# A change to a kernel

A Trainium2 kernel in raw Bass. Each change is traced through the code before it is run; then its result is given, and at the end why.

## The inputs

From the reference program:

~~~python
D_MODEL = 1024
BATCH = 1
SEQ = 1024
DEPTH = 2
HEAD_DIM = 64
N_HEADS_A = 8
N_HEADS_B = 8
W_A = N_HEADS_A * HEAD_DIM
W_B = N_HEADS_B * HEAD_DIM
DILATED_PAIRS = ((128, 1), (512, 4), (2048, 16))
DSW_BLOCK = 64
GRID_W = 64
NA_ROWS = 8
NA_COLS = 16
NA_COL_BLOCK = 16
NA_COL_REGION = NA_COL_BLOCK + NA_COLS
N_HEADS_C = D_MODEL // (2 * HEAD_DIM)
DIFF_BLOCK = 128
D_FF = -(-8 * D_MODEL // (3 * 256)) * 256
RMS_EPS = 1e-6
SUBLN_EPS = 1e-5
kernel_name = "hybrid_dilated_natten_diffattn_encoder"
_drawn_inputs = setup_inputs
def setup_inputs(seed: int = 0) -> dict:
    key = jax.random.key(seed)
    ks = jax.random.split(key, 24)
    f32 = jnp.float32
    def w(k, shape, fan_in):
        return jax.random.normal(k, shape, f32) * fan_in ** -0.5
    def gain(k, n):
        return 1.0 + 0.02 * jax.random.normal(k, (n,), f32)
    D = D_MODEL
    WC = N_HEADS_C * 2 * HEAD_DIM
    return {
        "x": jax.random.normal(ks[0], (BATCH, SEQ, D), f32),
        "a0_norm": gain(ks[1], D),
        "a0_w_in": w(ks[2], (D, 3 * W_A + 3 * W_B), D),
        "a0_w_out": w(ks[3], (W_A + W_B, D), W_A + W_B),
        "a0_rpb": 0.1 * jax.random.normal(ks[4], (N_HEADS_B, 2 * NA_ROWS - 1, 2 * NA_COLS - 1), f32),
        "f0_norm": gain(ks[5], D),
        "f0_w_gate": w(ks[6], (D, D_FF), D),
        "f0_w_up": w(ks[7], (D, D_FF), D),
        "f0_w_down": w(ks[8], (D_FF, D), D_FF),
        "a1_norm": gain(ks[9], D),
        "a1_w_qkv": w(ks[10], (D, 3 * WC), D),
        "a1_w_out": w(ks[11], (WC, D), WC),
        "a1_lam_q1": 0.1 * jax.random.normal(ks[12], (HEAD_DIM,), f32),
        "a1_lam_k1": 0.1 * jax.random.normal(ks[13], (HEAD_DIM,), f32),
        "a1_lam_q2": 0.1 * jax.random.normal(ks[14], (HEAD_DIM,), f32),
        "a1_lam_k2": 0.1 * jax.random.normal(ks[15], (HEAD_DIM,), f32),
        "a1_subln": gain(ks[16], 2 * HEAD_DIM),
        "f1_norm": gain(ks[17], D),
        "f1_w_gate": w(ks[18], (D, D_FF), D),
        "f1_w_up": w(ks[19], (D, D_FF), D),
        "f1_w_down": w(ks[20], (D_FF, D), D_FF),
        "final_norm": gain(ks[21], D),
    }
def setup_inputs(seed=0):
    import zlib
    import numpy as np
    out = dict(_drawn_inputs(seed))
    spreads = {}
    factors = {'a0_norm': 5.161,
     'a0_rpb': 4.173,
     'f0_norm': 2.894,
     'a1_norm': 3.099,
     'a1_lam_q2': 200.0,
     'a1_subln': 26.054,
     'f1_norm': 14.59,
     'final_norm': 20.719}
    for name, (base, spread) in spreads.items():
        noise = np.random.default_rng([zlib.crc32(name.encode()), seed]).standard_normal(out[name].shape)
        drawn = base * np.exp(spread * noise) if base else spread * noise
        out[name] = __import__('jax').numpy.asarray(drawn.astype(out[name].dtype))
    for name, factor in factors.items():
        out[name] = (out[name] * factor).astype(out[name].dtype)
    return out
~~~

## The kernel

This version passes the check below. Parts that the changes do not touch are left out, as marked.

~~~python
import math
import numpy as np
import concourse.bass as bass
from concourse import mybir
D = 1024
T = 1024
KC = D // 128
DH = 64
F = 2816
FT = F // 128
NP = 8
NQ = T // 128
# ... lines 13 to 15 left out
GRID, ROWS, COLS = 64, 8, 16
# ... lines 17 to 19 left out
TAB_B = (EDGE_ROWS + MID_ROWS) * GRID
BAND, NCLS = 64, 4
TAB_N = 3 * 256
TAB_A = TAB_N + 3 * 128
PROJ = 3 * NP
FG = FT // 2
# ... lines 26 to 47 left out
def bias_start(kind, n, near=True):
# ... lines 49 to 52 left out
    first = 2 * key_tiles("B", n)[0] - 2 * n
# ... lines 54 to 56 left out
def build(nc, x_in, wstrips, wdown, gains, subln, lams, ali_a, ali_c, tab_b, out):
# ... lines 58 to 66 left out
    GAIN = sb("GAIN", [128, 5, KC])
# ... lines 68 to 75 left out
    CN = sb("CN", [128, 2, 2, NQ])
# ... lines 77 to 93 left out
    KS = sb("KS", [128, 2, 2, T], f32r)
    QS = sb("QS", [128, 2, T], f32r)
# ... lines 96 to 114 left out
    SM = sb("SM", [128, 3, 2, 2, 2, NQ])
# ... lines 116 to 120 left out
    YE = sb("YE", [128, 2, T])
# ... lines 122 to 165 left out
    Y = sb("Y", [128, KC, T])
# ... lines 167 to 177 left out
    PS = nc.alloc_psum_tensor("PS", [128, 8, 512], f32)
    S_BANK, T_BANK, PV_BANK, FILL_BANK = (0, 2), 4, 6, 7
# ... lines 180 to 183 left out
    def kind_of(P):
        return "A" if P < 4 else "B" if P < 8 else "C"
    def e_tile(kind, m, n, P=0):
        if P == 7 and n % 2:
            return EK[:, m, :]
        return (EC1 if m else EC0)[:, n % 2, :] if kind == "C" else (E1 if m else E0)
    def bias_tile(kind, par):
        return BIASC[:, par, :] if kind == "C" else (BIAS1 if par else BIAS0)
# ... lines 192 to 197 stand in the diff
    def place_of(P, k):
        return LATE_ORDER[k] if late(P) else (k - 2) % 6 if P == 0 else k
    def strip_idx(P, k):
        return strip_of(P, P // 8) + ((k - 2) % 6 // 2 if late(P) or P == 0 else k // 2)
    def slot_of(P, k):
        return (1 if k >= 4 else 0) if late(P) else strip_idx(P, k) % 2
    def batches(P):
        return 5 if kind_of(P) == "A" else 2
    def v_before(P):
        return 5 * min(P, 4) + 2 * max(0, P - 4)
    def v_tiles(P, b):
        par = P % 2
        if kind_of(P) == "A":
            n_tiles = {0: VS[:, par, 0:3, :], 2: VS[:, par, 3:7, :], 4: VS[:, par, 7:8, :]}
            return n_tiles[b] if b % 2 == 0 else VC[:, par, b // 2:NQ:2, :]
        return (VSC if P >= 8 else VS)[:, par, 4 * b:4 * b + 4, :]
    def v_columns(P, b):
        if kind_of(P) != "A":
            return [VFLAT[:, 512 * b + 128 * j:512 * b + 128 * j + 128] for j in range(4)]
# ... lines 217 to 223 stand in the diff
        return v_before(P + 1) + [0, 0, 2, 2, 4, 4, 5, 5][n]
    def f(ap):
        return ap.bitcast(f32)
    S = {}
    for name in ("ones_ready ident_ready gains_full small_full consts_ready lam_ready acc_zeroed "
                 "raw_full0 raw_full1 w_hi w_lo "
# ... lines 230 to 233 left out
                 "fill_done fill_evac kq_hi kq_lo tv_done vhi_done vlo_done "
# ... lines 235 to 242 left out
        S[name] = nc.alloc_semaphore(name)
# ... lines 244 to 263 left out
    def half(h):
# ... lines 265 to 317 left out
    def turned_v(P, n):
# ... lines 319 to 322 left out
        if late(P):
            first, second = {0: ([], [0]), 1: ([1], [])}.get(n, ([], []))
            return [(P, b) for b in first], [(P, b) for b in second]
        first, second = {1: ([0], [1]), 3: ([2], [3]), 5: ([4], [])}.get(n, ([], []))
# ... lines 327 to 331 left out
    def at_slots(P, n, m, kind, half):
# ... lines 333 to 336 left out
        src = banks(T_BANK, 2)[:, 0:128 * nk].rearrange("p (k q) -> p k q", k=nk)
        if nk == 4:
            src = PS[:, T_BANK + m, :].rearrange("p (k q) -> p k q", k=4)
# ... lines 340 to 356 left out
    def sync_program(e):
# ... lines 358 to 362 left out
        def load_x(src):
            for c in range(4):
                e.dma_start(X[:, 2 * c:2 * c + 2, :], src[:, 2 * c:2 * c + 2, :]).then_inc(S[f"x_full{c}"], 16)
        def bias(P, par, kind):
# ... lines 367 to 369 left out
            else:
                src, w = (ali_a[P], TAB_A) if kind == "A" else (tab_b[P - 4], TAB_B)
                e.dma_start(bias_tile(kind, par)[:, :, 0:w], src).then_inc(S[f"bias_full{par}"], 16)
# ... lines 373 to 391 left out
        def merge_first(P):
            e.wait_ge(S["pv_done"], 2 + unit(3, NQ - 1, 1, "A") + 1)
# ... lines 394 to 446 left out
        def out_projection(o):
# ... lines 448 to 471 left out
            e.wait_ge(S["t_done"], t_count(8 * o + 7, NQ - 1, 1 - o, kind_of(8 * o + 7)))
# ... lines 473 to 531 left out
        def load_first(i):
            a, b = X_PIECES[i]
            e.dma_start(X[:, a:b, half(0)], x_in[:, a:b, half(0)]).then_inc(S[f"xa_full{i}"], 16)
# ... lines 535 to 540 left out
        for c in range(4):
            e.dma_start(X[:, 2 * c:2 * c + 2, half(1)],
                        x_in[:, 2 * c:2 * c + 2, half(1)]).then_inc(S[f"x_full{c}"], 16)
# ... lines 544 to 549 left out
        for i in range(2 * KC):
# ... lines 551 to 553 left out
            e.dma_start(x_dram[:, i % KC, half(i // KC)], X[:, i % KC, half(i // KC)]).then_inc(S["x_saved"], 16)
# ... lines 555 to 558 left out
        for h in range(2):
            for k in STORED:
# ... lines 561 to 564 left out
                e.dma_start(out[:, k, half(h)], X[:, k, half(h)]).then_inc(S["out_full"], 16)
        e.wait_ge(S["out_full"], 32 * KC)
    def pool_program(e):
        e.memset(ONES[:, :], 1.0).then_inc(S["ones_ready"], 1)
        e.memset(IDENT[:, :], 0.0).then_inc(S["ident_ready"], 1)
        e.memset(EPS[:, 0:1], RMS_EPS).then_inc(S["ones_ready"], 1)
        e.memset(EPS[:, 1:2], SUBLN_EPS).then_inc(S["ones_ready"], 1)
        e.wait_ge(S["ident_ready"], 1)
        e.affine_select(out=IDENT[:, :], in_=IDENT[:, :], compare_op=ALU.not_equal, fill=1.0, base=0,
# ... lines 574 to 583 stand in the diff
            e.tensor_tensor(CW[:, 0], CE[:, 0], near[:, 1], ALU.mult).then_inc(S["cw_done"], 1)
            e.tensor_tensor(CW[:, 1], CE[:, 1], far[:, 1], ALU.mult).then_inc(S["cw_done"], 1)
            e.wait_ge(S["cw_done"], 3 * P + 2)
            e.tensor_tensor(CL[:, :], CW[:, 0], CW[:, 1], ALU.add).then_inc(S["cw_done"], 1)
        def merge_start(P):
            w = T // 4
            e.wait_ge(S["mgy_full"], 16 * (P + 1))
# ... lines 591 to 594 left out
        def merge_rest(P):
# ... lines 596 to 598 left out
            for r in range(NCLS):
                z = MZ[:, w * r:w * r + w]
                e.tensor_tensor(z, z, MA[:, r:T:NCLS], ALU.mult).then_inc(S["mg_done"], 1)
            for r in range(NCLS):
                e.wait_ge(S["mg_done"], 12 * P + 5 + r)
                y = MY[:, r:T:NCLS]
                e.tensor_tensor(y, y, MZ[:, w * r:w * r + w], ALU.add).then_inc(S["mg_done"], 1)
        def attention(layer):
# ... lines 607 to 609 left out
            for P in range(P0, P0 + 8):
# ... lines 611 to 620 left out
                if P % 8 == 7:
                    continue
# ... lines 623 to 640 left out
    def act_program(e):
        def w_split(w, slot, layer, used=None):
            if used:
                e.wait_ge(S[used[0]], used[1])
            for x in range(2):
                e.wait_ge(S[f"raw_full{x}"], raws_strip(w, layer))
                e.activation(WS[:, 2 * slot + x, 0, :], WR[:, x, :], ACT.Copy).then_inc(S["w_hi"], 1)
        def prep_chunk(N, j, b):
            e.wait_ge(S["sadd"], 8 * NORM[N] + j)
            e.activation(SQO[:, b, :], X[:, j, :], ACT.Square).then_inc(S["sq_done"], 1)
            e.activation(FH[:, :, j, :], X[:, j, :].rearrange("p (h q) -> p h q", h=2), ACT.Copy,
                         scale=GAIN[:, N, bass.ds(j, 1)]).then_inc(S["xhi_done"], 1)
        def first_norm():
            def high(j, h):
# ... lines 655 to 658 left out
                e.activation(HH[:, j, half(h)], X[:, j, half(h)], ACT.Copy,
                             scale=GAIN[:, 0, j:j + 1]).then_inc(S["phi_done"], 1)
            def square(j):
                e.activation(SQP[:, j, :], X[:, j, :], ACT.Square).then_inc(S["psq_done"], 1)
            def w_high(w, x):
                e.wait_ge(S[f"raw_full{x}"], raws_strip(w, 0))
                e.activation(WS[:, 2 * w + x, 0, :], WR[:, x, :], ACT.Copy).then_inc(S["w_hi"], 1)
# ... lines 666 to 674 left out
            for j in range(KC):
                high(j, 1)
# ... lines 677 to 684 left out
            e.activation(RT[:, 0, :], PS[:, SSQ_BANK, 0:NQ], ACT.Sqrt, scale=1.0 / D,
# ... lines 686 to 688 left out
            e.activation(RSTD[:, :], banks(SSQ_BANK, 2), ACT.Copy).then_inc(S["prstd_done"], 1)
        def root(N):
            e.wait_ge(S["ssq_done"], NORM[N] + 1)
            e.activation(RT[:, 0, :], PS[:, SSQ_BANK, 0:NQ], ACT.Sqrt, scale=1.0 / D,
                         bias=EPS[:, 0:1]).then_inc(S["sqrt_done"], 1)
        def rstd(N):
            e.wait_ge(S["spread_done"], NORM[N] + 1)
            e.activation(RSTD[:, :], banks(SSQ_BANK, 2), ACT.Copy).then_inc(S["rstd_done"], 1)
        def prep_half(n, i):
# ... lines 698 to 701 left out
            e.activation(SQE[:, j % 2, half(h)], X[:, j, half(h)], ACT.Square).then_inc(S["hsq_done"], 1)
            if n == 0:
                e.activation(HH[:, j, half(h)], X[:, j, half(h)], ACT.Copy,
                             scale=GAIN[:, 2, j:j + 1]).then_inc(S["hhi_done"], 1)
            elif j in SELF_SCALED:
                e.wait_ge(S["hsq_done"], 16 * n + i + 1)
                e.activation(X[:, j, half(h)], X[:, j, half(h)], ACT.Copy,
                             scale=GAIN[:, 4, j:j + 1]).then_inc(S["xg_done"], 1)
        def root_half(n, h):
            e.wait_ge(S["hsum_done"], 8 * n + 4 * h + 4)
            e.activation(RT[:, 0, 4 * h:4 * h + 4], PS[:, h, 4 * h:4 * h + 4], ACT.Sqrt, scale=1.0 / D,
                         bias=EPS[:, 0:1]).then_inc(S["hsqrt_done"], 1)
        def rstd_half(n, h):
            e.wait_ge(S["hspread_done"], 2 * n + h + 1)
            e.activation(RSTD[:, half(h)], PS[:, spread_to(n, h), :], ACT.Copy).then_inc(S["hrstd_done"], 1)
        def exp(P, n, m, kind):
            k0, nk = key_tiles(kind, n)
            e.wait_ge(S["ttr_done"], 1 + 16 * P + 2 * n + m + 1)
            turned = t_count(P, n, m if kind != "C" else 0, kind) - (4 if P == 7 and n > 1 else 2)
            if P == 7 and n == 1:
                e.wait_ge(S["qk_done"], 8 * P)
            if turned > 0:
                e.wait_ge(S["t_done"], turned)
            if kind == "A":
                for s in range(2):
                    c = slice(256 * s, 256 * s + 256)
                    last = e.activation(e_tile(kind, m, n)[:, c], PS[:, 2 * (n % 2) + m, c], ACT.Exp, scale=-1.0,
                                        bias=SM[:, P % 3, s, 0, m, n:n + 1], accum_out=SM[:, P % 3, s, 1, m, n:n + 1])
                last.then_inc(S["exp_done"], 1)
                return
            total = LS[:, P % 2, m, n:n + 1] if kind != "C" else ST[:, n % 2, 3:4] if m else L0[:, P - 8, n:n + 1]
            e.activation(e_tile(kind, m, n, P)[:, 0:128 * nk], banks(S_BANK[m], 2)[:, 0:128 * nk], ACT.Exp, scale=-1.0,
                         bias=ST[:, n % 2, m:m + 1], accum_out=total).then_inc(S["exp_done"], 1)
        def kq_high(P, k):
# ... lines 736 to 744 stand in the diff
            k = v.shape[1]
            src = PS[:, PV_BANK, 0:128 * k]
            if kind_of(P) == "C":
                dst, src = v[:, :, 0:128], src.rearrange("p (k d) -> p k d", k=k)
            else:
                dst = v.rearrange("p k (m s d) -> p k m s d", m=2, s=2)[:, :, :, 0, :]
                src = src.rearrange("p (k m d) -> p k m d", k=k, m=2)
            e.activation(dst, src, ACT.Copy).then_inc(S["vhi_done"], 1)
        def hi(P, n, m, kind):
            e.wait_ge(S["t_done"], t_count(P, n, m, kind))
            e.wait_ge(S["pv_done"], unit(P, n, m, kind) + 1)
            dst, src = at_slots(P, n, m, kind, 0)
            e.activation(dst, src, ACT.Copy).then_inc(S["hi_done"], 1)
        def stats_out(P):
# ... lines 759 to 764 left out
            e.activation(CT[:, a:b, :], PS[0:32, PV_BANK, 128 * a:128 * b].rearrange("p (s q) -> p s q", q=128),
                         ACT.Copy).then_inc(S["st_copy"], 1)
# ... lines 767 to 773 left out
        def rows_out(P):
# ... lines 775 to 781 left out
            e.activation(CT[rows, 0, :], PS[rows, PV_BANK, 0:128], ACT.Copy).then_inc(S["rows_copied"], 1)
# ... lines 783 to 785 left out
        def weights_exp(P):
# ... lines 787 to 789 left out
            e.activation(CE[:, :, :], CD[:, :, :], ACT.Exp).then_inc(S["ce_done"], 1)
        def y_copy(P, n, m, kind):
            u, w = unit(P, n, m, kind), 512 if kind == "A" else 256
            e.wait_ge(S["pv_done"], u + 3)
            e.wait_ge(S[f"y_out{m}"], 1 + 64 * P + 16 * (n // 2 if P < 7 else 0))
            e.activation(YS[0:64, m, 0:w], PS[64:128, pv_bank(P, n, m), 0:w], ACT.Copy).then_inc(S["y_copy"], 1)
        def y_keep(P, n):
# ... lines 797 to 801 left out
            e.activation(to, PS[:, PV_BANK, 0:256], ACT.Copy).then_inc(S["y_done"], 1)
# ... lines 803 to 826 left out
        def y_high(o, k):
# ... lines 828 to 835 left out
            src = YE[:, k, :] if o == 0 and k < 2 else Y[:, k, :]
            e.activation(HH[:, k, :], src, ACT.Copy).then_inc(S["yhi_done"], 1)
        def begin(layer):
# ... lines 839 to 848 left out
            if layer == 0:
                e.wait_ge(S["lam_ready"], 2)
                e.activation(NEGLAM[:, 0:2], NEGLAM[:, 2:4], ACT.Exp).then_inc(S["lam_ready"], 1)
            for m in range(2):
                exp(P0, 0, m, kind)
        def attention_mixed():
            begin(0)
            for P, n, after, last, more in order(0):
                kind, w = kind_of(P), strip_of(P, 0)
                first, second = turned_v(P, n)
# ... lines 859 to 904 left out
        def attention_diff():
            begin(1)
            for P, n, after, last, more in order(1):
                w = strip_of(P, 1)
                first, second = turned_v(P, n)
                for v in rounded(P, n):
                    kq_high(*v)
                if not after:
                    y_root(0, KC - 1)
                    e.wait_ge(S["rt_turned"], 1)
                    e.activation(RH[0:64, :], PS[0:64, FILL_BANK, 128:256], ACT.Copy).then_inc(S["rt_high"], 1)
# ... lines 916 to 934 left out
        def out_projection(o):
            N = 2 * o + 1
            def w_half(w, slot, x):
                e.wait_ge(S[f"raw_full{x}"], raws_strip(w, o))
                e.activation(WS[:, 2 * slot + x, 0, :], WR[:, x, :], ACT.Copy).then_inc(S["w_hi"], 1)
# ... lines 940 to 962 left out
        def ffn(n):
            N = 2 * n + 1
            def high(slot, src):
                e.activation(WS[:, slot, 0, :], src, ACT.Copy).then_inc(S["w_hi"], 1)
# ... lines 967 to 975 left out
            def copy(g, at, bank, to):
                e.wait_ge(S["product_done"], products(n, g, at))
                e.activation(to, PS[:, bank, :], ACT.Copy).then_inc(S["copied"], 1)
            def silu(g, k, src, dst):
                e.wait_ge(S["gate_scaled"], N_SILU * n + 2 + 4 * (g - 1) + k + 1)
                e.activation(dst, src, ACT.Silu).then_inc(S["silu_done"], 1)
            def a_high_first(ff):
                e.wait_ge(S["tlo_done"], 4 * n + 4)
                e.wait_ge(S["prod_done"], N_SILU * n + 1 + ff)
                e.activation(AH[:, ff, :], SIL0[:, ff, :], ACT.Copy).then_inc(S["ahi_done"], 1)
            def a_high(g):
                e.wait_ge(S["d_done"], units(n, g - 2, 15))
                e.wait_ge(S["prod_done"], N_SILU * n + 2 + 4 * (g - 1))
                for ff in range(2):
                    e.activation(AH[:, ff, :], SIL[:, ff, :], ACT.Copy).then_inc(S["ahi_done"], 1)
            def a_block(g, k, ff, h):
                e.wait_ge(S["prod_done"], N_SILU * n + 2 + 4 * (g - 1) + k + 1)
                c = slice(512 * h, 512 * h + 512)
                e.activation(AH[:, ff, c], SIL[:, ff, c], ACT.Copy).then_inc(S["ahi_done"], 1)
            def scaled_chunk(c):
# ... lines 996 to 1000 left out
                for r in range(2):
                    k = c + 4 * r
                    e.activation(gx[:, 2 * r:2 * r + 2, :].rearrange("p a b -> p (a b)"), X[:, k, :], ACT.Copy,
                                 scale=GAIN[:, N, k:k + 1]).then_inc(S["gx_done"], 1)
            def t_high(c):
                e.wait_ge(S["tsum_done"], 16 * n + 4 * c + 4)
                e.activation(TH[:, c], (GXB if c % 2 else GXA)[:, :, :], ACT.Copy).then_inc(S["thi_done"], 1)
# ... lines 1008 to 1143 left out
    def dve_program(e):
        def w_split(w, slot):
            for x in range(2):
                e.wait_ge(S["w_hi"], 2 * w + x + 1)
                e.tensor_tensor(WS[:, 2 * slot + x, 1, :], WR[:, x, :], f(WS[:, 2 * slot + x, 0, :]),
                                ALU.subtract).then_inc(S["w_lo"], 1)
# ... lines 1150 to 1153 left out
        def prep_chunk(N, j, b):
# ... lines 1155 to 1159 left out
            e.scalar_tensor_tensor(out=FL[:, :, j, :], in0=X[:, j, :].rearrange("p (h q) -> p h q", h=2),
                                   scalar=GAIN[:, N, bass.ds(j, 1)], in1=f(FH[:, :, j, :]), op0=ALU.mult,
                                   op1=ALU.subtract).then_inc(S["xlo_done"], 1)
        def first_norm():
            def low(j, h):
                e.wait_ge(S["phi_done"], 8 * h + j + 1)
                e.scalar_tensor_tensor(out=HL[:, j, half(h)], in0=X[:, j, half(h)], scalar=GAIN[:, 0, j:j + 1],
                                       in1=f(HH[:, j, half(h)]), op0=ALU.mult,
                                       op1=ALU.subtract).then_inc(S["plo_done"], 1)
            def w_low(w, x):
                e.wait_ge(S["w_hi"], 2 * w + x + 1)
                e.tensor_tensor(WS[:, 2 * w + x, 1, :], WR[:, x, :], f(WS[:, 2 * w + x, 0, :]),
                                ALU.subtract).then_inc(S["w_lo"], 1)
# ... lines 1173 to 1197 left out
        def add_half(n, q):
# ... lines 1199 to 1202 left out
            e.tensor_tensor(ACCE[:, half(q % 2)], SQE[:, 0, half(h)], SQE[:, 1, half(h)], ALU.add).then_inc(S["hadd"], 1)
        def low_half(j, h):
            e.wait_ge(S["hhi_done"], 8 * h + j + 1)
            e.scalar_tensor_tensor(out=HL[:, j, half(h)], in0=X[:, j, half(h)], scalar=GAIN[:, 2, j:j + 1],
                                   in1=f(HH[:, j, half(h)]), op0=ALU.mult, op1=ALU.subtract).then_inc(S["hlo_done"], 1)
# ... lines 1208 to 1210 left out
        def scaled_half(k, h):
            e.wait_ge(S["hrstd_done"], 3 + h)
            e.scalar_tensor_tensor(out=X[:, k, half(h)], in0=X[:, k, half(h)], scalar=GAIN[:, 4, k:k + 1],
                                   in1=PS[:, spread_to(1, h), :], op0=ALU.mult,
                                   op1=ALU.mult).then_inc(S["out_ready"], 1)
        def evac(P, k, bank=FILL_BANK):
            e.wait_ge(S["fill_done"], 6 * P + place_of(P, k) + 1)
            half = k % 2
            c = 512 * half
            ps = PS[:, bank, :]
            r = RSTD[:, c:c + 512]
            if late(P):
                if k in (0, 1, 5):
                    e.wait_ge(S["kq_lo"], 4 * P + {5: 1, 0: 2, 1: 3}[k])
                elif k == 2:
                    e.wait_ge(S["kq_lo"], 4 * P)
                else:
                    e.wait_ge(S["tv_done"], v_before(P))
            elif P == 0:
                if k in (5, 0, 1):
                    e.wait_ge(S["kq_lo"], 4 * P + {5: 1, 0: 2, 1: 3}[k])
            elif k in (0, 1):
                e.wait_ge(S["kq_lo"], 4 * P - 2 + k)
                if P == 1:
                    e.wait_ge(S["tv_done"], v_before(P - 1) + (batches(P - 1) if k else (batches(P - 1) + 1) // 2))
            elif k in (3, 4):
                e.wait_ge(S["tv_done"], v_before(P) + (batches(P) if k == 4 else (batches(P) + 1) // 2))
            else:
                e.wait_ge(S["kq_lo"], 4 * P + (0 if k == 2 else 1))
            if k == 0 and kind_of(P) == "A":
# ... lines 1241 to 1247 stand in the diff
                e.scalar_tensor_tensor(out=staged(k), in0=ps, scalar=sign * DH ** -0.5, in1=r,
                                       op0=ALU.mult, op1=ALU.mult).then_inc(S["fill_evac"], 1)
        def vlo(P, b):
            e.wait_ge(S["vhi_done"], v_before(P) + b + 1)
            v = v_tiles(P, b)
            k = v.shape[1]
            src = PS[:, PV_BANK, 0:128 * k]
            if kind_of(P) == "C":
                dst, high, src = v[:, :, 128:256], v[:, :, 0:128], src.rearrange("p (k d) -> p k d", k=k)
            else:
                v = v.rearrange("p k (m s d) -> p k m s d", m=2, s=2)
                dst, high, src = v[:, :, :, 1, :], v[:, :, :, 0, :], src.rearrange("p (k m d) -> p k m d", k=k, m=2)
            e.tensor_tensor(dst, src, f(high), ALU.subtract).then_inc(S["vlo_done"], 1)
        def ttr(P, n, m):
            kind, par = kind_of(P), P % 2
# ... lines 1263 to 1267 left out
            if kind == "A":
                if P == 3 and n == 0:
                    e.wait_ge(S["cw_done"], 3 * (P - 2))
                for s in range(2):
                    c = bias_start("A", n, near=s == 0)
                    x = PS[:, 2 * (n % 2) + m, 256 * s:256 * s + 256]
                    last = e.tensor_tensor_reduce(out=x, in0=x, in1=table[:, m, c:c + 256], scale=1.0, scalar=3e38,
# ... lines 1275 to 1279 left out
            e.tensor_tensor_reduce(out=s, in0=s, in1=(table if kind == "C" else table[:, m, :])[:, c:c + 128 * nk],
                                   scale=-1.0 if kind == "B" else 1.0, scalar=3e38, op0=ALU.add, op1=ALU.min,
                                   accum_out=ST[:, n % 2, m:m + 1]).then_inc(S["ttr_done"], 1)
        def weights_first(P):
            e.wait_ge(S["cn_full"], 256 * (P + 1))
            near, far = SM[:, P % 3, 0].rearrange("p s m n -> p s (m n)"), CN[:, :, :, :].rearrange("p s m n -> p s (m n)")
            e.tensor_tensor(CL[:, :], near[:, 0], far[:, 0], ALU.min).then_inc(S["cd_done"], 1)
            e.wait_ge(S["cd_done"], 3 * P + 1)
            e.tensor_tensor(CD[:, 0], CL[:, :], near[:, 0], ALU.subtract).then_inc(S["cd_done"], 1)
            e.tensor_tensor(CD[:, 1], CL[:, :], far[:, 0], ALU.subtract).then_inc(S["cd_done"], 1)
# ... lines 1290 to 1334 left out
        def lo(P, n, m, kind):
            e.wait_ge(S["hi_done"], t_count(P, n, m, kind))
            dst, src = at_slots(P, n, m, kind, 1)
            e.tensor_tensor(dst, src, f(at_slots(P, n, m, kind, 0)[0]), ALU.subtract).then_inc(S["lo_done"], 1)
        def y_add(P, n, m):
            e.wait_ge(S["y_copy"], unit(P, n, m, "A") + 1)
# ... lines 1341 to 1343 left out
        def lam_sums():
# ... lines 1345 to 1348 left out
            e.reduce_sum(NEGLAM[:, 2:3], LP[:, 0, :], axis=mybir.AxisListType.X).then_inc(S["lam_ready"], 1)
            e.reduce_sum(NEGLAM[:, 3:4], LP[:, 1, :], axis=mybir.AxisListType.X).then_inc(S["lam_ready"], 1)
            e.tensor_scalar(SUBG[:, 1:2], SUBG[:, 0:1], 1.0 - LAM_INIT, None, ALU.mult).then_inc(S["consts_ready"], 1)
        def lam_last():
            e.wait_ge(S["lam_ready"], 3)
            e.tensor_tensor(NEGLAM[:, 3:4], NEGLAM[:, 1:2], NEGLAM[:, 0:1], ALU.subtract).then_inc(S["consts_ready"], 1)
# ... lines 1355 to 1378 left out
        def attention_mixed():
            begin(0)
            for P, n, after, last, more in order(0):
                kind, w = kind_of(P), strip_of(P, 0)
                first, second = turned_v(P, n)
# ... lines 1384 to 1433 left out
        def attention_diff():
# ... lines 1435 to 1437 left out
            for P, n, after, last, more in order(1):
                w = strip_of(P, 1)
                first, second = turned_v(P, n)
# ... lines 1441 to 1445 left out
                if not after:
                    y_reciprocal(0, KC - 1)
                    e.wait_ge(S["rt_high"], 1)
                    e.tensor_tensor(RH[64:128, :], PS[0:64, FILL_BANK, 128:256], f(RH[0:64, :]),
                                    ALU.subtract).then_inc(S["rt_low"], 1)
# ... lines 1451 to 1467 left out
        def y_low(o, k, i):
            e.wait_ge(S["yhi_done"], 8 * o + i + 1)
            src = YE[:, k, :] if o == 0 and k < 2 else Y[:, k, :]
            e.tensor_tensor(HL[:, k, :], src, f(HH[:, k, :]), ALU.subtract).then_inc(S["ylo_done"], 1)
        def out_projection(o):
            def w_half(w, slot, x):
                e.wait_ge(S["w_hi"], 2 * w + x + 1)
                e.tensor_tensor(WS[:, 2 * slot + x, 1, :], WR[:, x, :], f(WS[:, 2 * slot + x, 0, :]),
                                ALU.subtract).then_inc(S["w_lo"], 1)
# ... lines 1477 to 1497 left out
            N = 2 * o + 1
# ... lines 1499 to 1519 left out
        def ffn(n):
            N = 2 * n + 1
            def low(slot, src, count):
                e.wait_ge(S["w_hi"], count)
                e.tensor_tensor(WS[:, slot, 1, :], src, f(WS[:, slot, 0, :]), ALU.subtract).then_inc(S["w_lo"], 1)
# ... lines 1525 to 1528 left out
            def s_three(g, up):
# ... lines 1530 to 1532 left out
                at = 8 * (FG - 1) * n + 8 * (g - 1) + 4 * up
                e.tensor_tensor(S1[:, :], r21, r22, ALU.add).then_inc(S["s_ready"], 1)
                e.wait_ge(S["s_ready"], at + 1)
                e.tensor_tensor(r21, r11, r21, ALU.subtract).then_inc(S["s_ready"], 1)
                e.wait_ge(S["s_ready"], at + 2)
                e.tensor_tensor(r11, S1[:, :], r11, ALU.subtract).then_inc(S["s_ready"], 1)
            def s_fourth(g, up):
                r11, r12 = (raw_buffer(s) for s in ((2, 3) if up else (0, 1)))
                e.wait_ge(S["s_ready"], 8 * (FG - 1) * n + 8 * (g - 1) + 4 * up + 3)
                e.tensor_tensor(r12, r12, r11, ALU.subtract).then_inc(S["s_ready"], 1)
            def t_sums(c):
                gx = GXB if c % 2 else GXA
                e.wait_ge(S["gx_done"], 8 * n + 2 * c + 2)
                e.tensor_tensor(gx[:, 0, :], gx[:, 1, :], gx[:, 0, :], ALU.subtract).then_inc(S["tsum_done"], 1)
                e.wait_ge(S["tsum_done"], 16 * n + 4 * c + 1)
                e.tensor_tensor(gx[:, 1, :], gx[:, 3, :], gx[:, 1, :], ALU.subtract).then_inc(S["tsum_done"], 1)
                e.wait_ge(S["tsum_done"], 16 * n + 4 * c + 2)
                e.tensor_tensor(gx[:, 3, :], gx[:, 3, :], gx[:, 0, :], ALU.subtract).then_inc(S["tsum_done"], 1)
                e.wait_ge(S["tsum_done"], 16 * n + 4 * c + 3)
                e.tensor_tensor(gx[:, 2, :], gx[:, 2, :], gx[:, 3, :], ALU.subtract).then_inc(S["tsum_done"], 1)
            def t_low(c):
                e.wait_ge(S["thi_done"], 4 * n + c + 1)
                e.tensor_tensor(TL[:, c], (GXB if c % 2 else GXA)[:, :, :], f(TH[:, c]),
                                ALU.subtract).then_inc(S["tlo_done"], 1)
# ... lines 1557 to 1568 left out
            def d_add(pair, u, at=None):
                at = u if at is None else at
                e.wait_ge(S["d_done"], units(n, pair, at))
                xs = X[:, u // 2, 512 * (u % 2):512 * (u % 2) + 512]
                e.tensor_tensor(xs, PS[:, D_BANK + at % 4, :], xs, ALU.add).then_inc(S["d_free"], 1)
            def a_low(g, ff, src):
                e.wait_ge(S["ahi_done"], N_A * n + 2 * (g - 1) + ff + 1)
                e.tensor_tensor(AL[:, ff, :], src[:, ff, :], f(AH[:, ff, :]), ALU.subtract).then_inc(S["alo_done"], 1)
            def a_low_block(k, ff, h):
                e.wait_ge(S["ahi_done"], N_A * (n + 1) - 4 + k + 1)
                c = slice(512 * h, 512 * h + 512)
                e.tensor_tensor(AL[:, ff, c], SIL[:, ff, c], f(AH[:, ff, c]), ALU.subtract).then_inc(S["alo_done"], 1)
# ... lines 1581 to 1757 left out
    def pe_program(e):
        def three(ps, wh, wl, xh, xl, start, stop, on=False):
# ... lines 1760 to 1762 left out
        def sums(src, bank, done, at=0):
# ... lines 1764 to 1804 left out
        def fill(P, k, a, b, layer, prep=None, bank=None):
# ... lines 1806 to 1808 left out
            if a == 0 and bank is None:
                e.wait_ge(S["fill_evac"], 6 * P + place_of(P, k))
            ps = PS[:, FILL_BANK if bank is None else bank, :]
            for g in range(a, b):
# ... lines 1813 to 1821 left out
                last = e.matmul(ps, wt, xt, start=g == 0, stop=g == 23)
            if b == 24:
                last.then_inc(S["fill_done"], 1)
        def tv(P, b, now, n):
            e.wait_ge(S["fill_evac"], 6 * P + place_of(P, 1 if b >= batches(P) // 2 else 0) + 1)
            e.wait_ge(S["y_done"], 1 + unit(now, n, 0, kind_of(now)))
# ... lines 1828 to 1851 left out
                        LR[:, r].rearrange("p a m n -> p (a m n)"), IDENT[:, :]).then_inc(S["rows_turned"], 1)
        def qk(P, n):
            kind = kind_of(P)
            k0, nk = key_tiles(kind, n)
            if kind == "A":
                e.wait_ge(S["kq_lo"], 4 * P + (3 if n == 0 else 4))
                if 8 * P + n > 1:
# ... lines 1859 to 1884 stand in the diff
            e.wait_ge(S["exp_done"], 1 + 16 * P + 2 * n)
            if P == 8 and n == 0:
                e.wait_ge(S["fill_evac"], 6 * P + 3)
            q = slice(128 * n, 128 * n + 128)
            for c in range(0, nk, 4):
                wd = 128 * min(4, nk - c)
                k = slice(128 * (k0 + c), 128 * (k0 + c) + wd)
                for i, (a, b) in enumerate(((0, 0), (0, 1), (1, 0))):
                    for m in range(2):
                        r = slice(64 * m, 64 * m + 64)
                        last = e.matmul(PS[:, S_BANK[m] + c // 4, 0:wd], QS[r, a, q], KS[r, P % 2, b, k],
                                        start=i == 0, stop=i == 2)
            last.then_inc(S["qk_done"], 1)
        def turn(P, n, m, kind):
# ... lines 1899 to 1904 left out
            if kind == "A":
                if t > 2:
                    e.wait_ge(S["lo_done"], 1 + t - 2)
                for i, k in enumerate((2, 0, 3, 1) if n % 2 else (0, 2, 1, 3)):
                    last = e.transpose(PS[:, T_BANK + m, 128 * i:128 * i + 128],
                                       e_tile(kind, m, n)[:, 128 * k:128 * k + 128], IDENT[:, :])
# ... lines 1911 to 1915 left out
            src = e_tile(kind, m, n, P)
            for k in range(nk):
                last = e.transpose(PS[:, bank + k // 4, 128 * (k % 4):128 * (k % 4) + 128],
                                   src[:, 128 * k:128 * k + 128], IDENT[:, :])
            last.then_inc(S["t_done"], 1)
        def pv(P, n, m):
            kind, par = kind_of(P), P % 2
# ... lines 1923 to 1928 left out
            elif bank == PV_BANK:
                e.wait_ge(S["y_done"], 1 + u)
            else:
                e.wait_ge(S["fill_evac"], 6 * P + 6)
            if kind == "A":
# ... lines 1934 to 2003 left out
        def attention_mixed():
            begin(0)
            for P, n, after, last, more in order(0):
                kind = kind_of(P)
                first_part, second_part = fills_at(P, n)
                first, second = turned_v(P, n)
# ... lines 2010 to 2066 left out
        def attention_diff():
            begin(1)
            for P, n, after, last, more in order(1):
                first_part, second_part = fills_at(P, n)
                first, second = turned_v(P, n)
# ... lines 2072 to 2083 left out
                if not more:
                    if n == 3:
                        e.wait_ge(S["fill_evac"], 96)
# ... lines 2087 to 2116 left out
        def out_projection(o):
# ... lines 2118 to 2131 left out
            with e.Fori(1, KC // 2) as i:
                for b in range(2):
                    j = 2 * i + b
                    w = W_OUT[o] + j
                    for h in range(2):
                        ps = PS[:, 2 * b + h, :]
# ... lines 2138 to 2145 left out
        def ffn(n):
            N = 2 * n + 1
# ... lines 2148 to 2158 left out
            def down_unit(pair, slot, u, at=None):
                j, h = u // 2, u % 2
                at = u if at is None else at
                e.wait_ge(S["d_free"], 16 * FG * n + 16 * pair + at + 1)
# ... lines 2163 to 2239 left out
            for ff in range(2):
                e.wait_ge(S["alo_done"], N_A * (n + 1) - (1 if ff else 3))
                for j in range(2):
# ... lines 2243 to 2245 left out
                    done = three(PS[:, D_BANK + j, :], w_tile(0, 0, c), w_tile(0, 1, c), AH[:, ff, half(0)],
                                 AL[:, ff, half(0)], ff == 0, ff == 1)
# ... lines 2248 to 2287 left out
        def _(e):
            pe_program(e)
def tables():
    p = np.arange(128)[:, None]
    slopes = np.exp2(-np.arange(1, 9, dtype=np.float64))[:, None, None]
    rel = np.arange(256)[None, :] - BAND - p
# ... lines 2294 to 2300 stand in the diff
    a = np.concatenate([n, slopes * (NCLS * step)[None] + fixed[None]], axis=2)
    a = a.reshape(4, 2, 128, TAB_A).transpose(0, 2, 1, 3)
    c = slopes * np.abs(np.arange(BIAS_W)[None, :] - 128 * (NQ - 1) - p)[None]
    return a.astype(np.float32), c.astype(np.float32)
def table_b_index():
    par, col = np.divmod(np.arange(128), GRID)
    first = np.clip(col - COLS // 2, 0, GRID - COLS)
    k = np.arange(GRID)
    inside = (k >= first[:, None]) & (k < first[:, None] + COLS)
    dc = k[None] - col[:, None] + COLS - 1
    rows = []
    for start, n, window in ((-6, EDGE_ROWS, None), (-4, MID_ROWS, (-4, 3))):
        for u in range(start, start + n):
# ... lines 2314 to 2317 left out
            rows.append(np.where(ok[:, None] & inside, dr[:, None] * (2 * COLS - 1) + dc, -1))
    return np.concatenate(rows, axis=1)
def strips(w, order):
    w = w.reshape(KC, 128, -1)
    s = np.stack([w[:, :, c:c + 128] for c in order])
    s = s.reshape(len(order), 2, 4, 128, 128).transpose(0, 1, 3, 2, 4)
    return s.reshape(len(order), 2, 128, 512)
def kernel(x, a0_norm, a0_w_in, a0_w_out, a0_rpb, f0_norm, f0_w_gate, f0_w_up, f0_w_down,
# ... lines 2326 to 2329 left out
    n = lambda a: np.asarray(a)
# ... lines 2331 to 2333 left out
    def gate_up(g, u):
        s = [strips(n(w), range(0, F, 128)).reshape(FG, 2, 2, 128, 512) for w in (g, u)]
        return np.concatenate(s, axis=1).reshape(2 * FT, 2, 128, 512)
    cols = list(range(0, D, 128))
    wstrips = np.concatenate([
        strips(n(a0_w_in), order0), strips(n(a0_w_out), cols), gate_up(f0_w_gate, f0_w_up),
        strips(n(a1_w_qkv), order1), strips(n(a1_w_out), cols), gate_up(f1_w_gate, f1_w_up)])
    wdown = np.stack([n(f0_w_down), n(f1_w_down)]).reshape(2 * FG, 2, 128, DOWN, 256)
    wdown = wdown.transpose(0, 3, 2, 1, 4).reshape(2 * FG, DOWN, 128, 512)
    gains = np.stack([n(g).reshape(KC, 128).T for g in (a0_norm, f0_norm, a1_norm, f1_norm, final_norm)], axis=1)
    lams = np.stack([n(a1_lam_q1), n(a1_lam_k1), n(a1_lam_q2), n(a1_lam_k2)])
    ali_a, ali_c = tables()
    index = table_b_index()
    rpb = n(a0_rpb).reshape(8, -1)
    tab_b = np.where(index < 0, np.float32(-BIG), rpb[:, np.maximum(index, 0)]).astype(np.float32)
    tab_b = tab_b.reshape(4, 2, 128, TAB_B).transpose(0, 2, 1, 3)
# ... lines 2350 to 2362 left out
~~~

## The check

Each version is built for the chip and then run in the instruction-level simulator with its race detector on. The run must end, and the outputs must be finite and agree with the reference within bounds. A version can fail by a data race, a semaphore race, a deadlock, NaN or inf, wrong values, a read of memory that it has not written, or a refusal by the build. The simulator fills memory that was never written with NaN and refuses most reads of bytes that still belong to an earlier tile.

## Change 1, to the kernel above

~~~diff
--- before.py
+++ after.py
@@ -192,6 +192,14 @@
     def staged(k):
         return FS[:, 512 * ((k % 3 + 1) % 3):512 * ((k % 3 + 1) % 3) + 512]
     VFLAT = FS[:, 512:3 * 512 + BAND]
+    def by_class(ap):
+        return ap.rearrange("p (j r) -> p r j", r=NCLS)
+    def key_half(keys, P, h):
+        if kind_of(P) != "A":
+            return keys[:, 512 * h:512 * h + 512]
+        return keys.rearrange("p (r h j) -> p h r j", r=NCLS, h=2)[:, h]
+    def staged_half(P, k):
+        return staged(k).rearrange("p (r j) -> p r j", r=NCLS) if kind_of(P) == "A" and k in (2, 3) else staged(k)
     LATE_ORDER = {2: 0, 3: 1, 4: 2, 0: 3, 1: 4, 5: 5}
     def late(P):
         return P >= 4
@@ -217,7 +225,8 @@
         if b % 2:
             h = b // 2
             return [VFLAT[:, 512 * h + r:512 * h + 512:NCLS] for r in range(NCLS)]
-        return [VFLAT[:, BAND + 128 * j:BAND + 128 * j + 128] for j in {0: range(3), 2: range(3, 7), 4: [7]}[b]]
+        return [by_class(VFLAT[:, BAND + 128 * j:BAND + 128 * j + 128])
+                for j in {0: range(3), 2: range(3, 7), 4: [7]}[b]]
     def issued(P, n):
         if P >= 3:
             return v_before(P) + (kind_of(P) == "B") if late(P) and n == 0 else v_before(P + 1)
@@ -574,10 +583,11 @@
                         pattern=[[-1, 128]], channel_multiplier=1).then_inc(S["ident_ready"], 1)
         def kq_low(P, k):
             e.wait_ge(S["kq_hi"], 4 * P + k - 1)
-            c = 512 * (k % 2)
-            high, low = (KS[:, P % 2, 0], KS[:, P % 2, 1]) if k < 4 else (QS[:, 0], QS[:, 1])
-            e.tensor_tensor(low[:, c:c + 512], staged(k), f(high[:, c:c + 512]),
-                            ALU.subtract).then_inc(S["kq_lo"], 1)
+            if k < 4:
+                high, low = (key_half(KS[:, P % 2, x], P, k % 2) for x in range(2))
+            else:
+                high, low = (QS[:, x, 512 * (k % 2):512 * (k % 2) + 512] for x in range(2))
+            e.tensor_tensor(low, staged_half(P, k), f(high), ALU.subtract).then_inc(S["kq_lo"], 1)
         def weights_second(P):
             near, far = SM[:, P % 3, 0].rearrange("p s m n -> p s (m n)"), CN[:, :, :, :].rearrange("p s m n -> p s (m n)")
             e.wait_ge(S["ce_done"], P + 1)
@@ -736,9 +746,8 @@
             e.wait_ge(S["fill_evac"], 6 * P + place_of(P, k) + 1)
             if k >= 4 and P % 8:
                 e.wait_ge(S["qk_done"], 8 * (P - 1) + (8 if k == 5 else 4 if kind_of(P) == "C" else 7))
-            c = 512 * (k % 2)
-            high = KS[:, P % 2, 0] if k < 4 else QS[:, 0]
-            e.activation(high[:, c:c + 512], staged(k), ACT.Copy).then_inc(S["kq_hi"], 1)
+            high = key_half(KS[:, P % 2, 0], P, k % 2) if k < 4 else QS[:, 0, 512 * (k % 2):512 * (k % 2) + 512]
+            e.activation(high, staged_half(P, k), ACT.Copy).then_inc(S["kq_hi"], 1)
         def vhi(P, b):
             e.wait_ge(S["tv_done"], v_before(P) + b + 1)
             v = v_tiles(P, b)
@@ -1241,7 +1250,9 @@
                 if P:
                     e.wait_ge(S["tv_done"], v_before(P))
                 e.tensor_tensor(FS[:, 3 * 512:3 * 512 + BAND], ps[:, 0:BAND], RSTD[:, 0:BAND], ALU.mult)
-            if k < 4:
+            if kind_of(P) == "A" and k in (2, 3):
+                e.tensor_tensor(staged_half(P, k), by_class(ps), by_class(r), ALU.mult).then_inc(S["fill_evac"], 1)
+            elif k < 4:
                 e.tensor_tensor(staged(k), ps, r, ALU.mult).then_inc(S["fill_evac"], 1)
             else:
                 sign = 1.0 if kind_of(P) == "B" else -1.0
@@ -1859,26 +1870,33 @@
                     e.wait_ge(S["exp_done"], 1 + 2 * (8 * P + n - 1))
                 if P == 0 and n == 0:
                     e.wait_ge(S["fill_evac"], 4)
-                t = 128 * n - BAND
                 near = slice(128 * n, 128 * n + 128)
                 far = slice(n // 2 + 512 * (n % 2), 512 * (n % 2) + 512, NCLS)
+                w = BAND // NCLS
                 for i, (a, b) in enumerate(((0, 0), (0, 1), (1, 0))):
                     for m in range(2):
                         r = slice(64 * m, 64 * m + 64)
-                        ps, q, k = PS[:, 2 * (n % 2) + m, :], QS[r, a, near], KS[r, P % 2, b, :]
+                        ps, q = PS[:, 2 * (n % 2) + m, :], QS[r, a, near]
+                        keys = KS[r, P % 2, b, :].rearrange("p (c j) -> p c j", c=NCLS)
+                        at = w * (2 * n - 1)
                         if 0 < n < NQ - 1:
-                            e.matmul(ps[:, 0:256], q, k[:, t:t + 256], start=i == 0, stop=False)
-                        elif n == 0:
-                            e.matmul(ps[:, 0:BAND], q, k[:, 0:BAND], start=i == 0, stop=False)
-                            e.matmul(ps[:, BAND:256], q, k[:, 0:256 - BAND], start=False, stop=False)
-                        else:
-                            e.matmul(ps[:, 0:256 - BAND], q, k[:, t:T], start=i == 0, stop=False)
-                            e.matmul(ps[:, 256 - BAND:256], q, k[:, T - BAND:T], start=False, stop=False)
+                            for u in range(2):
+                                e.matmul(ps[:, 128 * u:128 * u + 128], q, keys[:, :, at + 2 * w * u:at + 2 * w * u + 2 * w],
+                                         start=i == 0 and u == 0, stop=False)
+                            continue
+                        u = 0 if n == 0 else 1
+                        half = ps[:, 128 * u:128 * u + 128].rearrange("p (c x j) -> p c x j", c=NCLS, x=2)
+                        edge = keys[:, :, 0:w] if n == 0 else keys[:, :, T // NCLS - w:]
+                        whole = at + 2 * w * (1 - u)
+                        e.matmul(ps[:, 128 - 128 * u:256 - 128 * u], q, keys[:, :, whole:whole + 2 * w], start=i == 0, stop=False)
+                        for x in range(2):
+                            e.matmul(half[:, :, x], q, edge, start=False, stop=False)
                 for i, (a, b) in enumerate(((0, 0), (0, 1), (1, 0))):
                     for m in range(2):
                         r = slice(64 * m, 64 * m + 64)
                         last = e.matmul(PS[:, 2 * (n % 2) + m, 256:512], QS[r, a, far],
-                                        KS[r, P % 2, b, n // 2:T:NCLS], start=False, stop=i == 2)
+                                        KS[r, P % 2, b, T // NCLS * (n // 2):T // NCLS * (n // 2) + T // NCLS],
+                                        start=False, stop=i == 2)
                 last.then_inc(S["qk_done"], 1)
                 return
             e.wait_ge(S["kq_lo"], 4 * P + (3 if n < 4 else 4))
@@ -2294,7 +2312,8 @@
     near = np.where(np.abs(rel) <= BAND, 0.0, BIG)
     first, last = near.copy(), near.copy()
     first[:, 0:BAND], last[:, 256 - BAND:] = BIG, BIG
-    n = np.concatenate([slopes * np.abs(rel)[None] + m[None] for m in (first, near, last)], axis=2)
+    by_class = np.arange(256).reshape(2, 32, NCLS).transpose(0, 2, 1).reshape(-1)
+    n = np.concatenate([(slopes * np.abs(rel)[None] + m[None])[:, :, by_class] for m in (first, near, last)], axis=2)
     step = np.abs(np.arange(3 * 128)[None, :] - 128 - p)
     count = (step <= 64).astype(int) + (step % 4 == 0)
     fixed = np.where(count > 0, -np.log(np.maximum(count, 1)), BIG)
~~~

### Trace

1. The hunks, in order.
 - New helpers `by_class`, `key_half`, `staged_half`: views of FS, KS and any 512-column operand.
 - `v_columns`: even batches of kind A return class-ordered columns of VFLAT.
 - `kq_low` (Pool): writes KS/QS from FS through the new views; increments `kq_lo`.
 - `kq_high` (ACT): writes KS/QS high through the views; increments `kq_hi`.
 - `evac` (DVE): for kind A, k of 2 or 3, reads the fill bank and RSTD through `by_class`; increments `fill_evac`.
 - `qk` (PE): kind A keys come from class-ordered KS into banks `2*(n%2)+m`; increments `qk_done`.
 - `tables`: near tables permuted by a new local `by_class`.

2. Layout of a staged key half. For k=2, `by_class(ps)` is "p (j r) -> p r j": element (r, j) is ps column 4j+r, shape [128,4,128]. RSTD is taken the same way, so each product pairs one token with its own rstd. The output `staged(2).rearrange("p (r j)")` puts (r, j) at slot column 128r+j. One input is PSUM and one is SBUF, which suits VectorE; the shapes agree. The same 512 columns are covered as before. Does any byte move to another slot? `staged(k)` gives k=2 slot 0 and k=3 slot 1, as before.

3. Layout in KS. `key_half` views 1024 columns as (r h j) with r=4, h=2, hence j=128, and takes h: element (r, j) lies at 256r+128h+j. For k=3, h=1, token 512+4j+r lies at 256r+128+j, which is 256·(token%4)+token//4. The two halves together name every column once. ACT and Pool use the same view, and `f(high)` only changes dtype at the same width. Pool touches SBUF only. Queries keep their old slices, and for kinds B and C both helpers return the old slices.

4. Does a class read start before both halves are written? Each class spans both halves. `qk` waits `kq_lo >= 4*P + (3 if n == 0 else 4)`. `kq_low` for k waits `kq_hi >= 4P+k-1`, which gives the order 2, 3, 4, 5 and values 1, 2, 3, 4; for P=0 the count needed at n=0 is 3, so k=2, 3 and 4 are in. Each low part follows its high part through `kq_hi`. The old far read `n // 2:T:NCLS` also spanned both halves at n=0, consistent with this. Overwrite side: P writes parity P%2 while P-1 reads the other; the byte set is the same over the two halves.

5. Middle trip, n=3. w=64//4=16 and at=16·5=80. u=0 reads j=80..111 of each class, tokens 320..447; the old start was t=320. u=1 starts at j=112, tokens 448..575, ending where t+256=576 ended. Columns are 128u+32c+j', token 320+128u+4j'+c. The start flag is set only for i=0, u=0; by the Trainium skill's PSUM page that clears the bits of the whole 2 KiB bank, so u=1 and then the far columns overwrite on i=0 and add for i=1 and 2. Nothing later in the group starts again.

6. First trip, n=0. at=-16, but it is not used as a start: u=0, whole=-16+32=16, tokens 64..191 into columns 128..255, with start at i=0. The edge is j=0..15, tokens 0..63. `half` views columns 0..127 as (c x j) = 4·2·16; x=1 is window position 4(16+j)+c, i.e. tokens 0..63 at positions 64..127. x=0 is a finite duplicate. Are the edge columns added onto old data? The whole matmul now comes first for each m and clears the bits, so the i=0 edges overwrite and later ones add. All 256 columns get written.

7. Last trip, n=7. at=16·13=208; u=1, whole=208, tokens 832..959 into columns 0..127. The edge is `T // NCLS - w` = 240 to 256, tokens 960..1023, into columns 128..255 with x=0 real and x=1 duplicate. All in range.

8. Do the masks match? The index is arange(256).reshape(2,32,4).transpose(0,2,1): entry (u,c,j) is 128u+4j+c, the order of step 5. For `first`, positions below 64 become u=0, j<16, which is x=0. For `last`, positions from 192 become u=1, j>=16, which is x=1. The permutation is applied after the masks, and each table stays 256 wide, so TAB_N=768 holds. The body of `bias_start` is partly left out; it is unchanged and the widths are too.

9. Do V rows follow the same order? VFLAT column 64+128j starts tile j at token 64+128j, a multiple of 4, so `by_class` gives row 32r+i for token 64+128j+4i+r. For n=3, tiles 2 and 3 start at tokens 320 and 448, matching step 5. Tile 7 holds tokens 960..1023 and then the 64-column copy of tokens 0..63: i<16 is 960..1023 and i>=16 is 0..63. That matches n=7's x=0 real half and n=0's x=1 real half. E is turned in whole 128-column slices, so rows and columns permute alike; row minimum and sum do not depend on order.

10. Far part. `T // NCLS * (n // 2)` is 256·(n//2); n=7 reads 768..1023, class 3 in rising j. The old read 3:1024:4 gave the same order, so the `b % 2` batches of V and the far table need no change. Other readers of KS: the kinds B and C branch reads natural columns, and those pairs write natural columns.

11. Names. `half` becomes local inside `qk`; the printed body of `qk` calls no `half(...)`. `by_class` in `tables` is a separate local. `evac` assigns its own `half` already, and `staged_half` does not use that name.

12. Operand legality. The whole matmuls have a two-dimensional output of 128 columns and a [64,4,32] moving operand; counts agree. Edge matmuls have [128,4,16] against [64,4,16]. Later dimensions are element steps inside a partition, which the Trainium skill's SBUF page permits. In `tv`, `by_class` gives a [128,4,32] operand to the transpose; its call is among the left-out lines, and the Trainium skill does not say whether the builder wants equal ranks. No printed line objects, so this remains the open risk.

13. Added neighbours. Extra PE matmuls sit between the old waits; `last` is still the last far matmul, and PE matmuls complete in program order, so `qk_done` covers them all. No wait or increment was removed: `kq_lo`, `kq_hi` and `fill_evac` each keep one per call.

14. Weighing. Key order, mask order and V row order agree at n=0, 3 and 7, and the accumulate flags hold. The riskiest new access is the edge pair written without start; the line `start=i == 0, stop=False` on the whole matmul before it closes that. A build refusal over operand rank is possible but unsupported by any printed line. The forecast is a pass.

Verdict before the run: it passes the check (chance of passing: 82 in 100).

### Result

The version was refused by the build.

~~~text
AssertionError: matmul: the stationary operand (lhsT) lowers to [[1600, 128], [1, 4], [4, 32]], which must be a [K, M] pattern with exactly one free dimension (got 3 dims including the partition dim); slice or rearrange lhsT so its free dims merge (the compiler back end: "RHS AP can only have one free dimension")
  line 2307, in _: pe_program(e)
  line 2282, in pe_program: attention_mixed()
  line 2046, in attention_mixed: tv(0, 0, P, n)
  line 1844, in tv: last = e.transpose(PS[:, PV_BANK, 128 * k:128 * k + 128], cols, IDENT[:, :])
~~~

## Trying a fix

The message refuses `lhsT` with pattern [[1600, 128], [1, 4], [4, 32]]: 128 rows of FS, whose pitch is 3*512+64 = 1600, then two free dimensions where the stationary operand may have one. In `tv` the call `e.transpose(..., cols, IDENT[:, :])` takes `cols` from `v_columns`, whose changed even-batch line wraps 128 columns in `by_class`. Steps 1 and 4 cannot merge as 4 classes of 32. Step 12 left only equal ranks open. V rows must therefore stay natural, and E must match them. No single FS order gives both the even windows and the stride-4 odd batches one dimension each. `exp` can supply the match: PSUM column 128u+32c+j goes to E column 128u+4j+c, while KS and the mask table keep class order. The other printed stationary operands, QS and E slices, have one free dimension.

~~~diff
--- before.py
+++ after.py
@@ -226,6 +226,5 @@
             h = b // 2
             return [VFLAT[:, 512 * h + r:512 * h + 512:NCLS] for r in range(NCLS)]
-        return [by_class(VFLAT[:, BAND + 128 * j:BAND + 128 * j + 128])
-                for j in {0: range(3), 2: range(3, 7), 4: [7]}[b]]
+        return [VFLAT[:, BAND + 128 * j:BAND + 128 * j + 128] for j in {0: range(3), 2: range(3, 7), 4: [7]}[b]]
     def issued(P, n):
         if P >= 3:
@@ -736,5 +735,9 @@
                 for s in range(2):
                     c = slice(256 * s, 256 * s + 256)
-                    last = e.activation(e_tile(kind, m, n)[:, c], PS[:, 2 * (n % 2) + m, c], ACT.Exp, scale=-1.0,
+                    to, src = e_tile(kind, m, n)[:, c], PS[:, 2 * (n % 2) + m, c]
+                    if s == 0:
+                        to = to.rearrange("p (u j c) -> p u c j", u=2, c=NCLS)
+                        src = src.rearrange("p (u c j) -> p u c j", u=2, c=NCLS)
+                    last = e.activation(to, src, ACT.Exp, scale=-1.0,
                                         bias=SM[:, P % 3, s, 0, m, n:n + 1], accum_out=SM[:, P % 3, s, 1, m, n:n + 1])
                 last.then_inc(S["exp_done"], 1)
~~~

The stationary operand of `tv` is one run of 128 columns again, and the near half of E returns to token order, so V rows and E columns agree. Both `exp` operands have shape [128, 2, 4, 32] and cover the same 256 columns, so waits and counts stand. The risk is three free dimensions together with `accum_out`; `vhi` already uses three without it. A fault in the edge matmuls could still show. A pass is likely. Chance of passing: 85 in 100.

The patched version passed the check.

The run confirms that one free dimension satisfies the build and that the reordering in `exp` gives right values with `accum_out` over three free dimensions; the patched version was not run on a chip. The patch cures the fault without changing a wait. It gives up class-ordered V rows and E columns, while KS and the mask tables keep class order. The two hunks were not run separately. The sentence above that no single FS order gives both the even windows and the odd batches one dimension each is true only of class-ordered windows: in the natural order, which the patch keeps for V, an even tile is a run of 128 columns and an odd one has a step of 4. The list of stationary operands above is not whole either: the printed lines also show `wt` in `fill` and an `LR` view in a transpose, which the change does not touch. The line of `tv` that takes `cols` from `v_columns` is left out; the pattern in the message, and the pass once that helper returns a plain slice, bear it out.

## Why change 1 failed

The rule is the message's own: a stationary operand takes exactly one free dimension. Before the change the even batches of `v_columns` returned a plain slice of VFLAT, which has one. The odd batches have one too, with a step of 4. The class-ordered view nests a step of 4 inside a step of 1, and no single step walks that order.

On a chip. The build refuses this version, so no program exists and nothing reaches a chip.

The trace in hindsight. Step 12 went wrong. It reached the right place, "`by_class` gives a [128,4,32] operand to the transpose", but asked only about equal ranks, and step 14 put a refusal down as "unsupported by any printed line". Neither asked which role the operand plays. The TensorE page describes a transpose as a matmul, `out = in.T @ identity`; set beside `lhsT.T @ rhs`, this makes the data the stationary operand. Step 12's appeal to later dimensions being element steps tells where an operand's elements lie, not how many free dimensions a stationary operand may have.

The arithmetic of steps 5 to 8 holds, and the patched version keeps those matmuls and tables. Step 9 also recounts correctly, but the row order that it checks could not be built with that view.

To carry over. When a change gives a rearranged view to a matmul or transpose, find which operand is stationary and write out its steps and counts: for the stationary operand, outside the DoubleRow modes, the free dimensions must merge into one.
